# Gate-side weight sums of the seven-product FFN tiles formed by accumulating DMAs on the Pool queue, with the first tile's split steps reordered

A Trainium2 kernel in raw Bass, reviewed for correctness before it was run.

## The reference

~~~python
import jax, jax.numpy as jnp
from jax import lax
import numpy as np
D_MODEL = 1024
BATCH = 1
SEQ = 512
DEPTH = 2
MEM_LEN = 256
D_FF = ((8 * D_MODEL // 3 + 255) // 256) * 256
D_MIX = D_MODEL
W_A = 3 * D_MIX // 8
W_B = 3 * D_MIX // 8
W_C = D_MIX - W_A - W_B
RG_BLOCK = 64
RG_HEADS = W_A // RG_BLOCK
RG_CONV_K = 4
RG_C = 8.0
GLA_HEADS = 4
GLA_DV = W_B // GLA_HEADS
GLA_DK = GLA_DV // 2
GLA_RANK = 16
GLA_TAU = 16.0
GLA_CHUNK = 64
CONV_K = 31
CONV_GROUPS = 4
XA_HEADS = 4
XA_HEAD_DIM = D_MODEL // XA_HEADS
ALPHA = (2.0 * DEPTH) ** 0.25
BETA = (8.0 * DEPTH) ** -0.25
EPS = 1e-5
SPLIT_SIZES = (W_A, W_A, GLA_HEADS * GLA_DK, GLA_HEADS * GLA_DK, W_B, W_B, GLA_RANK, 2 * W_C)
N_IN_COLS = 2 * W_A + 2 * GLA_HEADS * GLA_DK + 2 * W_B + GLA_RANK + 2 * W_C
kernel_name = "hybrid_rglru_gla_conformer_deepnorm"
def layer_norm(x, g, b):
    xf = x.astype(jnp.float32)
    mu = jnp.mean(xf, axis=-1, keepdims=True)
    var = jnp.mean(jnp.square(xf - mu), axis=-1, keepdims=True)
    y = (xf - mu) * lax.rsqrt(var + EPS)
    return (y * g + b).astype(x.dtype)
def swiglu(x, w_in, w_out):
    gate, up = jnp.split(x @ w_in, 2, axis=-1)
    return (jax.nn.silu(gate) * up) @ w_out
def causal_dwconv(x, w, b):
    k, c = w.shape
    y = lax.conv_general_dilated(x, w[:, None, :].astype(x.dtype), window_strides=(1,),
                                 padding=[(k - 1, 0)],
                                 dimension_numbers=("NWC", "WIO", "NWC"),
                                 feature_group_count=c)
    return y + b
def split_cols(h):
    idx = []
    acc = 0
    for s in SPLIT_SIZES[:-1]:
        acc += s
        idx.append(acc)
    return jnp.split(h, idx, axis=-1)
def _lin_combine(left, right):
    a1, b1 = left
    a2, b2 = right
    return a1 * a2, a2 * b1 + b2
def rglru_group(xa, ya, conv_w, conv_b, w_r, b_r, w_i, b_i, lam):
    bsz, s, w = xa.shape
    xc = causal_dwconv(xa, conv_w, conv_b)
    xh = xc.reshape(bsz, s, RG_HEADS, RG_BLOCK)
    r = jax.nn.sigmoid(jnp.einsum("bshi,hij->bshj", xh, w_r).reshape(bsz, s, w) + b_r)
    i = jax.nn.sigmoid(jnp.einsum("bshi,hij->bshj", xh, w_i).reshape(bsz, s, w) + b_i)
    log_a = -RG_C * r.astype(jnp.float32) * jax.nn.softplus(-lam.astype(jnp.float32))
    a = jnp.exp(log_a)
    u = jnp.sqrt(-jnp.expm1(2.0 * log_a)) * (i * xc).astype(jnp.float32)
    _, h = lax.associative_scan(_lin_combine, (a, u), axis=1)
    return (h * jax.nn.gelu(ya.astype(jnp.float32))).astype(xa.dtype)
def gla_chunked(q, k, v, log_alpha):
    bsz, s, h, dk = q.shape
    dv = v.shape[-1]
    n = s // GLA_CHUNK
    q = (q * (dk ** -0.5)).reshape(bsz, n, GLA_CHUNK, h, dk)
    k = k.reshape(bsz, n, GLA_CHUNK, h, dk)
    v = v.reshape(bsz, n, GLA_CHUNK, h, dv)
    bcum = jnp.cumsum(log_alpha.reshape(bsz, n, GLA_CHUNK, h, dk), axis=2)
    b_last = bcum[:, :, -1:]
    q_dec = q * jnp.exp(bcum)
    k_inv = k * jnp.exp(-bcum)
    scores = jnp.einsum("bnihd,bnjhd->bnhij", q_dec, k_inv)
    causal = jnp.tril(jnp.ones((GLA_CHUNK, GLA_CHUNK), dtype=bool))
    scores = jnp.where(causal, scores, 0.0)
    o_intra = jnp.einsum("bnhij,bnjhe->bnihe", scores, v)
    k_tail = k * jnp.exp(b_last - bcum)
    u = jnp.einsum("bnchd,bnche->bnhde", k_tail, v)
    decay = jnp.exp(b_last[:, :, 0])
    def step(state, inp):
        dec, inc = inp
        return dec[..., None] * state + inc, state
    init = jnp.zeros((bsz, h, dk, dv), jnp.float32)
    _, s_prev = lax.scan(step, init, (jnp.moveaxis(decay, 1, 0), jnp.moveaxis(u, 1, 0)))
    s_prev = jnp.moveaxis(s_prev, 0, 1)
    o_inter = jnp.einsum("bnihd,bnhde->bnihe", q_dec, s_prev)
    return (o_intra + o_inter).reshape(bsz, s, h, dv)
def gla_group(q, k, v, g, lr, w_gate, b_gate, norm_g):
    bsz, s, _ = q.shape
    f32 = jnp.float32
    gate_pre = (lr @ w_gate + b_gate).astype(f32)
    log_alpha = (jax.nn.log_sigmoid(gate_pre) / GLA_TAU).reshape(bsz, s, GLA_HEADS, GLA_DK)
    o = gla_chunked(q.astype(f32).reshape(bsz, s, GLA_HEADS, GLA_DK),
                    k.astype(f32).reshape(bsz, s, GLA_HEADS, GLA_DK),
                    v.astype(f32).reshape(bsz, s, GLA_HEADS, GLA_DV), log_alpha)
    o = o * lax.rsqrt(jnp.mean(jnp.square(o), axis=-1, keepdims=True) + EPS) * norm_g
    o = o.reshape(bsz, s, W_B) * jax.nn.silu(g.astype(f32))
    return o.astype(q.dtype)
def conformer_conv_group(c, dw_w, dw_b, gn_g, gn_b):
    bsz, s, _ = c.shape
    a, gate = jnp.split(c, 2, axis=-1)
    u = causal_dwconv(a * jax.nn.sigmoid(gate), dw_w, dw_b)
    uf = u.astype(jnp.float32).reshape(bsz, s, CONV_GROUPS, W_C // CONV_GROUPS)
    mu = jnp.mean(uf, axis=-1, keepdims=True)
    var = jnp.mean(jnp.square(uf - mu), axis=-1, keepdims=True)
    un = ((uf - mu) * lax.rsqrt(var + EPS)).reshape(bsz, s, W_C) * gn_g + gn_b
    return jax.nn.silu(un).astype(c.dtype)
def hybrid_mixer(x, w_in, rg_conv_w, rg_conv_b, rg_w_r, rg_b_r, rg_w_i, rg_b_i, rg_lambda,
                 gla_w_gate, gla_b_gate, gla_norm_g, cv_dw_w, cv_dw_b, cv_gn_g, cv_gn_b, w_out):
    xa, ya, q, k, v, g, lr, c = split_cols(x @ w_in)
    out_a = rglru_group(xa, ya, rg_conv_w, rg_conv_b, rg_w_r, rg_b_r, rg_w_i, rg_b_i, rg_lambda)
    out_b = gla_group(q, k, v, g, lr, gla_w_gate, gla_b_gate, gla_norm_g)
    out_c = conformer_conv_group(c, cv_dw_w, cv_dw_b, cv_gn_g, cv_gn_b)
    return jnp.concatenate([out_a, out_b, out_c], axis=-1) @ w_out
def memory_cross_attn(x, mem, w_q, w_kv, w_o):
    bsz, s, _ = x.shape
    m = mem.shape[1]
    q = (x @ w_q).reshape(bsz, s, XA_HEADS, XA_HEAD_DIM)
    k, v = jnp.split(mem @ w_kv, 2, axis=-1)
    k = k.reshape(bsz, m, XA_HEADS, XA_HEAD_DIM)
    v = v.reshape(bsz, m, XA_HEADS, XA_HEAD_DIM)
    scores = jnp.einsum("bshd,bmhd->bhsm", q, k).astype(jnp.float32) * (XA_HEAD_DIM ** -0.5)
    p = jax.nn.softmax(scores, axis=-1).astype(x.dtype)
    o = jnp.einsum("bhsm,bmhd->bshd", p, v).reshape(bsz, s, D_MODEL)
    return o @ w_o
def setup_inputs(seed: int = 0) -> dict:
    key = jax.random.key(seed)
    ks = iter(jax.random.split(key, 64))
    def nrm(shape, scale):
        return jax.random.normal(next(ks), shape, jnp.float32) * scale
    def gain(shape):
        return 1.0 + nrm(shape, 0.02)
    L = DEPTH
    u = jax.random.uniform(next(ks), (L, W_A), jnp.float32, minval=0.9, maxval=0.999)
    s_a = u ** (1.0 / RG_C)
    rg_lambda = jnp.log(s_a) - jnp.log1p(-s_a)
    xa_w_kv = jnp.concatenate([nrm((L, D_MODEL, D_MODEL), D_MODEL ** -0.5),
                               nrm((L, D_MODEL, D_MODEL), BETA * D_MODEL ** -0.5)], axis=-1)
    return {
        "x": nrm((BATCH, SEQ, D_MODEL), 1.0),
        "mem": nrm((BATCH, MEM_LEN, D_MODEL), 1.0),
        "ffn1_w_in": nrm((L, D_MODEL, 2 * D_FF), D_MODEL ** -0.5),
        "ffn1_w_out": nrm((L, D_FF, D_MODEL), BETA * D_FF ** -0.5),
        "ln1_g": gain((L, D_MODEL)),
        "ln1_b": nrm((L, D_MODEL), 0.02),
        "mix_w_in": nrm((L, D_MODEL, N_IN_COLS), D_MODEL ** -0.5),
        "rg_conv_w": nrm((L, RG_CONV_K, W_A), RG_CONV_K ** -0.5),
        "rg_conv_b": nrm((L, W_A), 0.01),
        "rg_w_r": nrm((L, RG_HEADS, RG_BLOCK, RG_BLOCK), RG_BLOCK ** -0.5),
        "rg_b_r": nrm((L, W_A), 0.01),
        "rg_w_i": nrm((L, RG_HEADS, RG_BLOCK, RG_BLOCK), RG_BLOCK ** -0.5),
        "rg_b_i": nrm((L, W_A), 0.01),
        "rg_lambda": rg_lambda,
        "gla_w_gate": nrm((L, GLA_RANK, GLA_HEADS * GLA_DK), GLA_RANK ** -0.5),
        "gla_b_gate": nrm((L, GLA_HEADS * GLA_DK), 0.01),
        "gla_norm_g": gain((L, GLA_DV)),
        "cv_dw_w": nrm((L, CONV_K, W_C), CONV_K ** -0.5),
        "cv_dw_b": nrm((L, W_C), 0.01),
        "cv_gn_g": gain((L, W_C)),
        "cv_gn_b": nrm((L, W_C), 0.02),
        "mix_w_out": nrm((L, D_MIX, D_MODEL), BETA * D_MIX ** -0.5),
        "ln2_g": gain((L, D_MODEL)),
        "ln2_b": nrm((L, D_MODEL), 0.02),
        "xa_w_q": nrm((L, D_MODEL, D_MODEL), D_MODEL ** -0.5),
        "xa_w_kv": xa_w_kv,
        "xa_w_o": nrm((L, D_MODEL, D_MODEL), BETA * D_MODEL ** -0.5),
        "ln3_g": gain((L, D_MODEL)),
        "ln3_b": nrm((L, D_MODEL), 0.02),
        "ffn2_w_in": nrm((L, D_MODEL, 2 * D_FF), D_MODEL ** -0.5),
        "ffn2_w_out": nrm((L, D_FF, D_MODEL), BETA * D_FF ** -0.5),
        "ln4_g": gain((L, D_MODEL)),
        "ln4_b": nrm((L, D_MODEL), 0.02),
    }
def reference(x, mem, ffn1_w_in, ffn1_w_out, ln1_g, ln1_b, mix_w_in, rg_conv_w, rg_conv_b,
              rg_w_r, rg_b_r, rg_w_i, rg_b_i, rg_lambda, gla_w_gate, gla_b_gate, gla_norm_g,
              cv_dw_w, cv_dw_b, cv_gn_g, cv_gn_b, mix_w_out, ln2_g, ln2_b, xa_w_q, xa_w_kv,
              xa_w_o, ln3_g, ln3_b, ffn2_w_in, ffn2_w_out, ln4_g, ln4_b):
    for l in range(DEPTH):
        x = layer_norm(ALPHA * x + 0.5 * swiglu(x, ffn1_w_in[l], ffn1_w_out[l]), ln1_g[l], ln1_b[l])
        mix = hybrid_mixer(x, mix_w_in[l], rg_conv_w[l], rg_conv_b[l], rg_w_r[l], rg_b_r[l],
                           rg_w_i[l], rg_b_i[l], rg_lambda[l], gla_w_gate[l], gla_b_gate[l],
                           gla_norm_g[l], cv_dw_w[l], cv_dw_b[l], cv_gn_g[l], cv_gn_b[l],
                           mix_w_out[l])
        x = layer_norm(ALPHA * x + mix, ln2_g[l], ln2_b[l])
        x = layer_norm(ALPHA * x + memory_cross_attn(x, mem, xa_w_q[l], xa_w_kv[l], xa_w_o[l]),
                       ln3_g[l], ln3_b[l])
        x = layer_norm(ALPHA * x + 0.5 * swiglu(x, ffn2_w_in[l], ffn2_w_out[l]), ln4_g[l], ln4_b[l])
    return x
_drawn_inputs = setup_inputs
def setup_inputs(seed=0):
    import zlib
    import numpy as np
    out = dict(_drawn_inputs(seed))
    spreads = {}
    factors = {'rg_conv_b': 6.127,
     'rg_b_r': 8.0,
     'rg_b_i': 8.0,
     'gla_w_gate': 2.94,
     'gla_b_gate': 8.0,
     'gla_norm_g': 8.0,
     'cv_dw_b': 8.0,
     'cv_gn_g': 8.0,
     'cv_gn_b': 8.0}
    for name, (base, spread) in spreads.items():
        noise = np.random.default_rng([zlib.crc32(name.encode()), seed]).standard_normal(out[name].shape)
        drawn = base * np.exp(spread * noise) if base else spread * noise
        out[name] = __import__('jax').numpy.asarray(drawn.astype(out[name].dtype))
    for name, factor in factors.items():
        out[name] = (out[name] * factor).astype(out[name].dtype)
    return out
~~~

## The kernel before

This version passed the check below.

Parts that the change does not touch are left out, as marked.

~~~python
import itertools
import concourse.bass as bass
from concourse import mybir
from contextlib import ExitStack
F32 = mybir.dt.float32
F32R = mybir.dt.float32r
U32 = mybir.dt.uint32
ALU = mybir.AluOpType
ACT = mybir.ActivationFunctionType
AX = mybir.AxisListType
LAYERS = 2
SEQ = 512
D = 1024
MEM = 256
D_FF = 2816
P = 128
KT = D // P
FT = D_FF // P
TT = SEQ // P
ALPHA = (2.0 * LAYERS) ** 0.25
EPS = 1e-5
W_A, W_B, W_C = 384, 384, 256
AT, CT = W_A // P, W_C // P
RG_K, CONV_K = 4, 31
HEADS, DK, DV, RANK, CHUNK = 4, 48, 96, 16, 64
NCHUNK = SEQ // CHUNK
LR_ROW = DV
DVT = 3
MIXK = AT + HEADS + CT
MIXT = AT + DVT + CT
XH, XD = 4, 256
XSCALE = XD ** -0.5
UNITS = 12
RAW, SPLIT = 4, 2
S_IN = (0, 119)
S_OUT = (44, 163)
S_MIX, S_K, S_MIXOUT, S_V, S_Q, S_AO = 60, 79, 87, 95, 103, 111
SLOTS = 179
V_SLOT = 11
MIX_SLOTS, MEM_SLOT = 19, 16
SEVEN_FROM, SEVEN_TO = 5, 14
SEVENS = SEVEN_TO - SEVEN_FROM
QUARTER = KT // 2 * P
def by_seven(s):
    return any(a + 2 * SEVEN_FROM <= s < a + 2 * SEVEN_TO for a in S_IN)
def is_gate(s):
    return (s - S_IN[s >= S_IN[1]]) % 2 == 0
def seven(layer, f, p):
# ... lines 49 to 59 left out
TOTAL = LAYERS * SLOTS
PLAIN = [0, *itertools.accumulate(int(not by_seven(i % SLOTS)) for i in range(TOTAL))]
# ... lines 62 to 65 left out
HALF = SEQ // 2
HALVES = (slice(0, HALF), slice(HALF, SEQ))
BY_HALVES = (True, False, True, True)
WHOLE = (KT - 1, KT, KT - 2, KT - 1)
Z_BASE, ZS = (0, 9, 17, 27), 36
SUM_BASE, SUMS = (0, 8, 16, 24), 32
HALF_BASE, HALF_TILES = (0, 0, 1, 3), 4
G_BASE, GROUPS = (0, 2, 3, 5), 7
X_BASE, XS = (0, 16, 24, 40), 56
# ... lines 75 to 80 left out
ROW, PITCH = SEQ + 2, SEQ + 64
RAW_NORMS = (0, 2, 3)
PART_BASE, PARTS = {0: 0, 2: 9, 3: 19}, 28
# ... lines 84 to 106 left out
V_LN = 0
V_CW = 64
V_CB = V_CW + RG_K * AT
V_BR = V_CB + AT
V_BI = V_BR + AT
V_LAM = V_BI + AT
V_BG = V_LAM + AT
V_NG = V_BG + 2
V_DW = V_NG + 1
V_DB = V_DW + CONV_K * CT
V_GG = V_DB + CT
V_GB = V_GG + CT
NV = V_GB + CT
VECTOR_LOADS = 4 + HEADS
C_ID, C_B64, C_MASK, C_START, C_AVG = 0, 128, 256, 384, 896
C_ONE = C_O96 = C_START
NC_ = 897
MIX_STEPS = [("xa", 0, 0, None), ("xa", 1, 1, None), ("xa", 2, 0, None),
             ("cg", 0, 1, None), ("ca", 0, 2, None), ("k", 0, 0, ("xa", 2)),
             ("k", 1, 1, ("cg", 0)), ("q", 0, 0, ("k", 0)), ("q", 1, 1, ("k", 1)),
             ("cg", 1, 0, ("q", 0)), ("ca", 1, 3, None), ("g", 0, 1, ("q", 1)),
             ("g", 1, 0, ("cg", 1)), ("g", 2, 1, ("g", 0)), ("ya", 0, 0, ("g", 1)),
             ("ya", 1, 1, ("g", 2)), ("ya", 2, 0, ("ya", 0))]
MIX_SLOT = {(k, i): n if n < V_SLOT else n + 2 for n, (k, i, _, _) in enumerate(MIX_STEPS)}
MIX_BANK = {(k, i): b for k, i, b, _ in MIX_STEPS}
BANK_FREE = {(k, i): w for k, i, _, w in MIX_STEPS}
MIX_TILES = [(k, i, None, None) for k, n in (("xa", 3), ("ya", 3), ("k", 2), ("q", 2), ("g", 4),
                                             ("ca", 2), ("cg", 2)) for i in range(n)]
MIX_AT = {(k, i): n for n, (k, i, _, _) in enumerate(MIX_TILES)}
def pieces(s):
    if S_MIXOUT <= s < S_V:
        return 2 + HEADS
    if s - S_MIX == MIX_SLOT["k", 0]:
        return 3
    return HEADS if s - S_MIX in [MIX_SLOT["g", j] for j in range(DVT)] else 1
def raw_count(n):
    return 16 * sum(pieces(i % SLOTS) for i in range(n % RAW, n + 1, RAW))
EVAC = ([("xa", 2), ("cg", 0), ("k", 0), ("k", 1), ("q", 0), ("q", 1),
         ("cg", 1)] + [("v", t) for t in range(4)] +
        [("g", 0), ("g", 1), ("g", 2), ("ya", 0), ("ya", 1), ("ya", 2)])
EVACS = len(EVAC)
EV = {e: n + 1 for n, e in enumerate(EVAC)}
MIX_ORDER = [("r", 0), ("r", 1), ("r", 2), ("h", 0), ("h", 1), ("h", 2), ("h", 3),
             ("c", 0), ("c", 1)]
MIXED = [("r", 0), ("r", 1), ("r", 2), ("h", 0), ("h", 1), ("h", 2), ("c", 0), ("c", 1)]
CONV_BANK = (2, 3)
SHORT_BANK = 3
V_BANK = (2, 0)
U_SPACE = 1088
SHIFT = U_SPACE + KT * MEM - 6 * SEQ
U_BANK = (6, 7, 4, 5)
KEY_BANK = (1, 0, 5, 6)
def q_bank(m):
    return m % 2 if m else 2
AO_BANK = (0, 1, 2, 3, 0, 1, 2, 3)
def hybrid_decoder(nc, x_in, mem_in, consts_in, vecs_in, mats_in, w_in1, w_out1, w_in2, w_out2,
                   w_mix, w_v, w_mixout, w_kv, w_q, w_o, out):
    ctx = ExitStack()
    with ctx:
        def sb(name, shape, dt=F32):
            return ctx.enter_context(nc.sbuf_tensor(name, shape, dt))
        def sem(name):
            return ctx.enter_context(nc.semaphore(name))
# ... lines 170 to 179 left out
        def in_raw(j):
            with ExitStack() as part:
                part.enter_context(nc.sbuf_tensor(f"before_spare{j}", [P, j * UNITS * P + 2 * QUARTER],
                                                  F32))
                return part.enter_context(nc.sbuf_tensor(f"spare{j}", [P, QUARTER], F32R))[:, :]
# ... lines 185 to 193 left out
        with ExitStack() as part:
            h_hi = part.enter_context(nc.sbuf_tensor("h_hi", [P, FT, SEQ], F32R))
            h_lo = part.enter_context(nc.sbuf_tensor("h_lo", [P, FT, SEQ], F32R))
        with ExitStack() as part:
            tmp = part.enter_context(nc.sbuf_tensor("tmp", [P, 2 * FT * SEQ], F32))
        def overlay(name, at, shape):
            with ExitStack() as part:
                part.enter_context(nc.sbuf_tensor("before_" + name, [P, at], F32))
                return part.enter_context(nc.sbuf_tensor(name, shape, F32R))
# ... lines 203 to 220 left out
        region_end = ctx.enter_context(nc.sbuf_tensor("region", [P, 2 * FT * SEQ], F32))
        psum = ctx.enter_context(nc.psum_tensor("psum", [P, 8, SEQ], F32))
        act_hi, act_lo = acts_hi[:, :, 0:SEQ], acts_lo[:, :, 0:SEQ]
        RAW_Z = {0: (acts_hi, acts_lo), 2: (z2_hi, z2_lo), 3: (acts_hi, acts_lo)}
        NORMED = {0: (x0_hi, x0_lo), 1: (act_hi, act_lo), 2: (act_hi, act_lo), 3: (x3_hi, x3_lo)}
# ... lines 226 to 255 left out
        XA_W, U_W = SEQ + RG_K - 1, SEQ + CONV_K - 1
# ... lines 257 to 259 left out
        XC = [tile(6 + t) for t in range(AT)]
        RR = [tile(9 + t) for t in range(AT)]
        II = [tile(12 + t) for t in range(AT)]
        EE = [tile(15 + t) for t in range(AT)]
        TH = [xa_pad[:, t, 0:SEQ] for t in range(AT)]
        CC = [tile(18 + t) for t in range(CT)]
        SQ = [u_pad[:, t, 0:SEQ] for t in range(CT)]
        KK = [tile(20 + t) for t in range(2)]
        QQ = [tile(22 + t) for t in range(2)]
        CU = [tile(24 + t) for t in range(2)]
        EB = [tile(26 + t) for t in range(2)]
        GP = [tile(28 + t) for t in range(2)]
        KI = [tile(30 + t) for t in range(2)]
# ... lines 273 to 275 left out
        SCORES = [tiles_of(37, 2), work[:, 0:2, :].rearrange("p t s -> p (t s)")]
        SC = [SCORES[h // 2][:, h % 2 * SEQ:(h % 2 + 1) * SEQ] for h in range(HEADS)]
        state = tmp[:, 39 * SEQ + SHIFT:39 * SEQ + SHIFT + (NCHUNK - 1) * 2 * DV].rearrange(
            "p (n g e) -> p n g e", n=NCHUNK - 1, g=2)
        GG = [tmp[:, 42 * SEQ:43 * SEQ], tmp[:, 43 * SEQ:44 * SEQ], tile(20)]
        YA = EE
        OO = [tile(9), tile(10), tile(11)]
        OSQ = [tile(24), tile(25), tile(26)]
# ... lines 284 to 287 left out
        t_sum = tmp[:, (FT + 6) * SEQ:(FT + 14) * SEQ].rearrange("p (j k s) -> p j k s", j=4,
                                                                 k=KT // 2)
        def raw_unit(n, u, count=1):
            return raw[:, n % RAW, u * QUARTER:(u + count) * QUARTER]
        def units(of, layer, f, r, u, count=1):
            return of[:, (ring(layer, S_IN[f]) + r) % SPLIT, u * QUARTER:(u + count) * QUARTER]
        def last_unit(layer, f, low):
            return spare[(layer * SLOTS + S_IN[f] + 1 + 2 * low) % RAW]
        def seven_banks(p):
            return (4, 5, 6) if p % 2 == 0 else (0, 1, 7)
# ... lines 298 to 304 left out
        x_loaded = [sem(f"x_loaded{part}") for part in range(4)]
        vectors_loaded, mem_loaded = sem("vectors_loaded"), sem("mem_loaded")
        raw_loaded = [sem(f"raw_loaded{j}") for j in range(RAW)]
        w_hi_made = sem("w_hi_made")
        slot_split = sem("slot_split")
        slot_multiplied = sem("slot_multiplied")
        eps_set, block32_set = sem("eps_set"), sem("block32_set")
        x_hi_made = sem("x_hi_made")
        x_split = sem("x_split")
        sums_made = sem("sums_made")
        unit_hi_made, unit_split = sem("unit_hi_made"), sem("unit_split")
        token_sums, token_sum_hi, token_sum_split = (sem("token_sums"), sem("token_sum_hi"),
                                                     sem("token_sum_split"))
        product_done, product_kept = sem("product_done"), sem("product_kept")
        gate_added, h_hi_made = sem("gate_added"), sem("h_hi_made")
        gate_silu = sem("gate_silu")
        h_made = sem("h_made")
        h_split = sem("h_split")
        z_added = sem("z_added")
# ... lines 324 to 379 left out
        def parameters(queue, layer):
            queue.dma_start(vecs[:, :], vecs_in[bass.ds(layer, 1)].rearrange(
                "a p n -> (a p) n")).then_inc(vectors_loaded, 16)
            m = mats_in[bass.ds(layer, 1)].rearrange("a p n -> (a p) n")
            queue.dma_start(mats[:, 0:2 * AT * P], m[:, 0:2 * AT * P]).then_inc(vectors_loaded, 16)
            queue.dma_start(mats[0:DK, 2 * AT * P:],
                          m[0:DK, 2 * AT * P:]).then_inc(vectors_loaded, 16)
            queue.dma_start(mats[DK:CHUNK, 2 * AT * P:],
                          m[LR_ROW:LR_ROW + RANK, 2 * AT * P:]).then_inc(vectors_loaded, 16)
            gain = vecs_in[bass.ds(layer, 1)].rearrange("a p n -> (a p) n")[0:DV, V_NG:V_NG + 1]
            for h in range(HEADS):
                queue.dma_start(norm_gain[h * 32:(h + 1) * 32, :].rearrange("i (j n) -> i j n", n=1),
# ... lines 392 to 395 left out
        def _(sp):
            def begin(layer, s):
                n = layer * SLOTS + s
                if n >= RAW and by_seven((n - RAW) % SLOTS):
                    gate = is_gate((n - RAW) % SLOTS)
                    sp.wait_ge(unit_split, 4 * seven_of(n - RAW) + (3 if gate else 4))
                elif n >= RAW:
                    sp.wait_ge(slot_split, plain(n - RAW + 1))
                return raw[:, n % RAW, 0:slot_width(s)], raw_loaded[n % RAW]
            def rows(dram, n):
                return dram[bass.ds(n, 1)].rearrange("a p n -> (a p) n")
            def by_tile(t):
                return t.rearrange("p (k c) -> p k c", c=P)
            def load(dram, layer, s, i, per_layer):
                to, loaded = begin(layer, s)
                src = rows(dram, layer * per_layer + i)
                sp.dma_start(to, src).then_inc(loaded, 16)
            def stage(dram, layer, s0, n, per_layer=None, first=0):
                for i in range(n):
                    load(dram, layer, s0 + i, first + i, per_layer or n)
            def load_x(part):
                sp.dma_start(x[:, 2 * part:2 * part + 2, :],
                             x_in[:, 2 * part:2 * part + 2, :]).then_inc(x_loaded[part], 16)
            def mix_tile(layer, kind, i):
                return rows(w_mix, layer * len(MIX_TILES) + MIX_AT[kind, i])
            def first_keys(layer, s):
                to, loaded = begin(layer, s)
                to, key, low = by_tile(to), by_tile(mix_tile(layer, "k", 0)), by_tile(
                    mix_tile(layer, "g", 0))
                sp.dma_start(to[:, :, 0:DK], key[:, :, 0:DK]).then_inc(loaded, 16)
                sp.dma_start(to[:, :, CHUNK:P], key[:, :, CHUNK:P]).then_inc(loaded, 16)
                sp.dma_start(to[:, :, DK:CHUNK],
                             low[:, :, LR_ROW:LR_ROW + RANK]).then_inc(loaded, 16)
            def head_gates(layer, s, j):
                to, loaded = begin(layer, s)
                for h in range(HEADS):
                    sp.dma_start(by_tile(to)[:, :, h * 32:(h + 1) * 32],
                                 by_tile(mix_tile(layer, "g", h))[:, :, j * 32:(j + 1) * 32]
                                 ).then_inc(loaded, 16)
            def mixed_weights(layer, s, m):
                to, loaded = begin(layer, s)
                src = rows(w_mixout, layer * KT + m)
                sp.dma_start(to[:, 0:AT * P], src[:, 0:AT * P]).then_inc(loaded, 16)
                for h in range(HEADS):
                    sp.dma_start(by_tile(to[h * 32:(h + 1) * 32, AT * P:(AT + DVT) * P]),
                                 src[0:DV, (AT + h) * P:(AT + h + 1) * P].rearrange(
                                     "(j i) c -> i j c", j=DVT)).then_inc(loaded, 16)
                sp.dma_start(to[:, (AT + DVT) * P:MIXT * P],
                             src[:, (AT + HEADS) * P:MIXK * P]).then_inc(loaded, 16)
            for layer in range(0, LAYERS):
                if layer == 0:
# ... lines 447 to 451 left out
                else:
                    stage(w_in1, layer, S_IN[0], 16, 44)
                    sp.wait_ge(x_hi_made, x_count(layer - 1, 3, KT - 1, 1))
                    sp.wait_ge(raw_lo_made, raw_part(layer - 1, 3, KT - 1, 1))
                    sp.wait_ge(half_biased, (raw_norm(layer - 1, 3) + 1) * KT)
                    parameters(sp, layer)
                    stage(w_in1, layer, S_IN[0] + 16, 28, 44, 16)
                stage(w_out1, layer, S_OUT[0], 16)
                for s in range(MIX_SLOTS):
# ... lines 461 to 463 left out
                    if s == MEM_SLOT:
                        sp.wait_ge(rg_scanned, layer * AT + AT)
                        sp.dma_start(mem_raw, mem_in).then_inc(mem_loaded, 16)
                    kind, i = MIX_STEPS[s if s < V_SLOT else s - 2][0:2]
                    if (kind, i) == ("k", 0):
# ... lines 469 to 481 left out
            for k in range(0, KT, 2):
                sp.wait_ge(x_finished, k + 2)
                sp.dma_start(out[:, k:k + 2, HALVES[0]],
                             x[:, k:k + 2, HALVES[0]]).then_inc(out_stored, 16)
            for k in range(0, KT, 2):
                sp.wait_ge(x_finished, KT + k // 2 + 1)
                if k < 4:
                    sp.wait_ge(x_odd_by_pool, k // 2 + 1)
                else:
                    sp.wait_ge(x_odd_by_dve, k // 2 - 1)
                sp.dma_start(out[:, k:k + 2, HALVES[1]],
                             x[:, k:k + 2, HALVES[1]]).then_inc(out_stored, 16)
            sp.wait_ge(out_stored, 128)
        @block.gpsimd
        def _(pool):
            def split(layer, s):
                n = layer * SLOTS + s
                pool.wait_ge(w_hi_made, plain(n + 1))
                width = slot_width(s)
                nc.gpsimd.tensor_tensor(w_lo[:, n % SPLIT, 0:width], raw[:, n % RAW, 0:width],
                                        w_hi[:, n % SPLIT, 0:width].bitcast(F32),
                                        ALU.subtract).then_inc(slot_split, 1)
            def split_x(layer, n, h, k):
                cols = HALVES[h]
                hi, lo = NORMED[n]
                pool.wait_ge(x_hi_made, x_count(layer, n, k + 1, h))
                nc.gpsimd.tensor_tensor(lo[:, k:k + 2, cols], x[:, k:k + 2, cols],
                                        hi[:, k:k + 2, cols].bitcast(F32),
                                        ALU.subtract).then_inc(x_split, 2)
            def half_bias(layer, n, k):
                c = V_LN + 16 * n + KT + k
                nc.gpsimd.tensor_scalar(x[:, k, HALVES[1]], x[:, k, HALVES[1]], vecs[:, c:c + 1],
                                        None, ALU.add).then_inc(half_biased, 1)
            def after_norm(layer, s, x_layer, n):
# ... lines 516 to 519 left out
                split(layer, s + 2)
                pool.wait_ge(x_split, x_count(x_layer, n, KT - 1, 1))
                split(layer, s + 3)
                if n == 0:
# ... lines 524 to 533 left out
                split(layer, s + 7)
            def bias(layer, k):
                c = V_LN + 16 + KT + k
                pool.wait_ge(x_split, x_count(layer, 1, KT - 1))
                nc.gpsimd.tensor_scalar(x[:, k, :], x[:, k, :], vecs[:, c:c + 1], None,
                                        ALU.add).then_inc(x_biased, 1)
            def slots(layer, s0, s1):
                for s in range(s0, s1):
                    split(layer, s)
            for layer in range(0, LAYERS):
                if layer == 0:
                    slots(layer, 0, 2)
                else:
                    after_norm(layer, 0, layer - 1, 3)
                slots(layer, 8 if layer else 2, S_IN[0] + 2 * SEVEN_FROM)
                slots(layer, S_IN[0] + 2 * SEVEN_TO, S_MIX)
                after_norm(layer, S_MIX, layer, 0)
                slots(layer, S_MIX + 8, S_K + 2)
                for k in range(AT):
                    split(layer, S_K + 2 + k)
                    pool.wait_ge(mixed_hi, layer * MIXT + k + 1)
                    nc.gpsimd.tensor_tensor(act_lo[:, k, :], mixed_tile(k),
                                            act_hi[:, k, :].bitcast(F32),
                                            ALU.subtract).then_inc(mixed_split, 1)
                slots(layer, S_K + 2 + AT, S_Q + 2)
                for k in range(KT):
                    bias(layer, k)
                    if k < KT - 2:
                        split(layer, S_Q + 2 + k)
                slots(layer, S_AO, S_IN[1])
                after_norm(layer, S_IN[1], layer, 2)
                slots(layer, S_IN[1] + 8, S_IN[1] + 2 * SEVEN_FROM)
                slots(layer, S_IN[1] + 2 * SEVEN_TO, SLOTS)
            m = work[:, 2, HALVES[0]].rearrange("p (a s) -> p a s", a=1).to_broadcast([P, 2, HALF])
            pool.wait_ge(last_copied, 1)
            pool.wait_ge(z_added, z_count(LAYERS - 1, 3, KT))
            for k in range(2, KT, 2):
                nc.gpsimd.tensor_tensor(x[:, k:k + 2, HALVES[1]], x[:, k:k + 2, HALVES[1]], m,
                                        ALU.subtract).then_inc(last_centered, 1)
            for k in (1, 3):
                pool.wait_ge(last_normed, k // 2 + 1)
                c = V_LN + 16 * 3 + k
                nc.gpsimd.tensor_scalar(x[:, k, HALVES[1]], x[:, k, HALVES[1]], vecs[:, c:c + 1],
                                        vecs[:, c + 8:c + 9], ALU.mult,
                                        ALU.add).then_inc(x_odd_by_pool, 1)
        @block.tensor
        def _(pe):
# ... lines 581 to 588 left out
            def hi_ready(layer, s):
                pe.wait_ge(w_hi_made, plain(layer * SLOTS + s + 1))
            def slot_ready(layer, s):
                pe.wait_ge(slot_split, plain(layer * SLOTS + s + 1))
            def tile_of(layer, s, o, operand, n, start=True, stop=True, hi_arrived=None,
                        lo_arrived=None):
# ... lines 595 to 774 left out
            def seven_products(layer, f, p):
# ... lines 776 to 783 left out
                def token_sum(j):
                    pe.wait_ge(token_sum_split, 4 * (2 * layer + f) + j + 1)
                    return t_hi[:, j, :, :], t_lo[:, j, :, :]
                pe.wait_ge(h_made, layer * (2 * FT) + f * FT + i - 1)
                pe.wait_ge(unit_split, 4 * c + 1)
                product(to_all, *weights_of(0, 0), *x_quarter(first, a), True)
# ... lines 790 to 803 left out
            def ffn(layer, f, n):
                base = layer * (2 * FT) + f * FT
                def pair(i):
# ... lines 807 to 813 left out
                    elif i >= 2:
                        pe.wait_ge(gate_silu, base + i - 1)
                        pe.wait_ge(h_made, base + i - 1)
                    if raw and not f and i == 3:
                        pe.wait_ge(x_returned, 2 * layer)
# ... lines 819 to 836 left out
                for m in range(KT - 1):
                    if m >= 2:
                        pe.wait_ge(z_added, z_count(layer, n, m - 2))
                    for r in range(2):
                        pe.wait_ge(h_split, base + (r + 1) * FT // 2)
                        tile_of(layer, S_OUT[f] + 2 * m + r, bank(out_bank(layer, f, m)),
                                hidden(r), FT // 2,
# ... lines 844 to 883 left out
            def mixer(layer):
                E = layer * EVACS
# ... lines 886 to 1192 left out
        def _(act):
            A = nc.scalar.activation
# ... lines 1195 to 1198 left out
            def w_hi_of(n):
                if n >= SPLIT and by_seven((n - SPLIT) % SLOTS):
                    gate = is_gate((n - SPLIT) % SLOTS)
                    act.wait_ge(product_done, 7 * seven_of(n - SPLIT) + (3 if gate else 6))
                elif n >= SPLIT:
                    act.wait_ge(slot_multiplied, plain(n - SPLIT + 1))
                if n < TOTAL:
                    act.wait_ge(raw_loaded[n % RAW], raw_count(n))
                    width = slot_width(n % SLOTS)
                    A(w_hi[:, n % SPLIT, 0:width], raw[:, n % RAW, 0:width],
# ... lines 1209 to 1333 left out
            def unit_hi(layer, f, p, u):
                c, n = seven(layer, f, p), layer * SLOTS + S_IN[f] + 2 * (SEVEN_FROM + p)
                if p:
                    act.wait_ge(product_done, 7 * (c - 1) + (2, 3, 6, 7)[u])
                elif u < 3:
                    act.wait_ge(slot_multiplied, plain(n - 1 if u < 2 else n))
                if u == 0:
                    act.wait_ge(raw_loaded[(n + 1) % RAW], raw_count(n + 1))
                    o, source = units(w_hi, layer, f, 0, 0, 2), raw_unit(n + 1, 0, 2)
                elif u == 1:
                    act.wait_ge(sums_made, 4 * c + 3)
                    o, source = units(w_hi, layer, f, 0, 2), raw_unit(n + 1, 0)
                elif u == 2:
                    act.wait_ge(sums_made, 4 * c + 2)
                    o, source = units(w_hi, layer, f, 1, 0, 3), raw_unit(n, 0, 3)
                else:
                    act.wait_ge(sums_made, 4 * c + 4)
                    o, source = last_unit(layer, f, 0), raw_unit(n + 1, 1)
                A(o, source, ACT.Copy).then_inc(unit_hi_made, 1)
            def seven_products(layer, f, p):
                c, i = seven(layer, f, p), SEVEN_FROM + p
                base = layer * (2 * FT) + f * FT
                first_plain = layer * SLOTS + S_IN[f] + 2 * SEVEN_TO
                to_up, to_all, to_gate = [psum[:, b, 0:HALF] for b in seven_banks(p)]
                last = p == SEVENS - 1
                def keep(name, source, done):
                    act.wait_ge(product_done, 7 * c + done)
                    A(kept(name), source, ACT.Copy).then_inc(product_kept, 1)
                def hidden_hi(i):
                    act.wait_ge(h_made, base + i + 1)
                    A(h_hi[:, i, :], work[:, 2, :], ACT.Copy).then_inc(h_hi_made, 1)
                if p:
                    act.wait_ge(gate_added, c)
                keep("p1", to_all, 1)
                if p:
                    hidden_hi(i - 1)
                if not last:
                    unit_hi(layer, f, p + 1, 0)
                keep("p16", to_all, 3)
                keep("p7", to_gate, 4)
                if last:
                    w_hi_of(first_plain)
                else:
                    unit_hi(layer, f, p + 1, 1)
                keep("p165", to_all, 5)
                if last:
                    w_hi_of(first_plain + 1)
                else:
                    unit_hi(layer, f, p + 1, 2)
                act.wait_ge(gate_added, c + 1)
                A(work[:, 0, :], work[:, 0, :], ACT.Silu).then_inc(gate_silu, 1)
                if last:
                    hidden_hi(i)
                else:
                    unit_hi(layer, f, p + 1, 3)
            def returned(n, parts):
                for part in parts:
# ... lines 1391 to 1393 left out
            def ffn(layer, f, n):
                base = layer * (2 * FT) + f * FT
                s0 = layer * SLOTS + S_IN[f]
                raw = norm_of(layer, f)
                for i in range(FT):
                    if i == SEVEN_FROM:
                        for p in range(SEVENS):
                            seven_products(layer, f, p)
                    if SEVEN_FROM <= i < SEVEN_TO:
                        continue
                    if raw and i == 0:
                        act.wait_ge(raw_normed, raw_norm(*raw) + 1)
                        A(work[:, 0, :], work[:, 0, :], ACT.Silu,
                          bias=sums[:, 1:2]).then_inc(gate_silu, 1)
                        continue
                    if i == SEVEN_FROM - 1:
                        unit_hi(layer, f, 0, 0)
                        unit_hi(layer, f, 0, 1)
                    else:
                        w_hi_of(s0 + 2 * i + SPLIT)
                    if i >= 2:
                        act.wait_ge(h_made, base + i - (i != SEVEN_TO))
                    if raw and not f and i == 1:
                        act.wait_ge(x_split, x_count(*raw, KT - 1, 1))
                        returned(3, range(0, 4))
                    A(work[:, i % 2, :], bank(hidden_bank(layer, f, i, 0)),
                      ACT.Silu).then_inc(gate_silu, 1)
                    if i == SEVEN_FROM - 1:
                        unit_hi(layer, f, 0, 2)
                        unit_hi(layer, f, 0, 3)
                    else:
                        w_hi_of(s0 + 2 * i + 1 + SPLIT)
                    if raw and not f and i == 1:
                        returned(3, range(4, 8)).then_inc(x_returned, 1)
                    if i == 2:
                        for j in range(4):
                            act.wait_ge(token_sums, 4 * (2 * layer + f) + j + 1)
                            A(t_hi[:, j, :, :], t_sum[:, j, :, :],
                              ACT.Copy).then_inc(token_sum_hi, 1)
                    if f == 0 and i in (15, 16):
                        decay_rates(layer, i - 15)
                root_table()
                s0 = layer * SLOTS + S_OUT[f]
                for m in range(KT - 1):
                    for r in range(2):
# ... lines 1439 to 1682 left out
        def _(dve):
            V = nc.vector
# ... lines 1685 to 1697 left out
            def done(layer, s):
                dve.wait_ge(slot_multiplied, plain(layer * SLOTS + s + 1))
            def raw_lo(layer, n, m, h, cols):
                c = V_LN + 16 * n
# ... lines 1702 to 1876 left out
            def sums_of_tokens(layer, f):
# ... lines 1878 to 1894 left out
                for j in range(4):
                    dve.wait_ge(token_sum_hi, 4 * (2 * layer + f) + j + 1)
                    V.tensor_tensor(t_lo[:, j, :, :], t[j], t_hi[:, j, :, :].bitcast(F32),
                                    ALU.subtract).then_inc(token_sum_split, 1)
            def unit_lo(layer, f, p, u):
                c, n = seven(layer, f, p), layer * SLOTS + S_IN[f] + 2 * (SEVEN_FROM + p)
                if u == 0:
                    o, hi = [units(w, layer, f, 0, 0, 2) for w in (w_lo, w_hi)]
                    source = raw_unit(n + 1, 0, 2)
                elif u == 1:
                    o, hi = [units(w, layer, f, 0, 2) for w in (w_lo, w_hi)]
                    source = raw_unit(n + 1, 0)
                elif u == 2:
                    o, hi = [units(w, layer, f, 1, 0, 3) for w in (w_lo, w_hi)]
                    source = raw_unit(n, 0, 3)
                else:
                    o, hi = last_unit(layer, f, 1), last_unit(layer, f, 0)
                    source = raw_unit(n + 1, 1)
                dve.wait_ge(unit_hi_made, 4 * c + u + 1)
                V.tensor_tensor(o, source, hi.bitcast(F32), ALU.subtract).then_inc(unit_split, 1)
            def weight_sums(layer, f, p):
                n = layer * SLOTS + S_IN[f] + 2 * (SEVEN_FROM + p)
                dve.wait_ge(raw_loaded[n % RAW], raw_count(n))
                V.tensor_tensor(raw_unit(n, 2), raw_unit(n, 0), raw_unit(n + 1, 0),
                                ALU.add).then_inc(sums_made, 1)
                dve.drain()
                V.tensor_tensor(raw_unit(n, 0), raw_unit(n, 0), raw_unit(n, 1),
                                ALU.add).then_inc(sums_made, 1)
                dve.drain()
                V.tensor_tensor(raw_unit(n + 1, 0), raw_unit(n + 1, 0), raw_unit(n, 0),
                                ALU.add).then_inc(sums_made, 1)
                dve.drain()
                V.tensor_tensor(raw_unit(n + 1, 1), raw_unit(n + 1, 1), raw_unit(n + 1, 0),
                                ALU.add).then_inc(sums_made, 1)
            def seven_products(layer, f, p):
                c, i = seven(layer, f, p), SEVEN_FROM + p
                base = layer * (2 * FT) + f * FT
                to_up, to_all, to_gate = [psum[:, b, 0:HALF] for b in seven_banks(p)]
                up_bank = seven_banks(p)[0]
                gate, h = work[:, 0, :], work[:, 2, :]
                more = p < SEVENS - 1
                if more:
                    unit_lo(layer, f, p + 1, 0)
                    weight_sums(layer, f, p + 1)
                    unit_lo(layer, f, p + 1, 1)
                dve.wait_ge(product_done, 7 * c + 2)
                dve.wait_ge(product_kept, 4 * c + 1)
                V.tensor_tensor(to_up, to_up, kept("p1"), ALU.add)
                dve.wait_ge(product_kept, 4 * c + 4)
                V.tensor_tensor(gate[:, HALVES[1]], kept("p7"), kept("p165"), ALU.subtract)
                dve.wait_ge(product_done, 7 * c + 6)
                V.tensor_tensor(gate[:, HALVES[0]], to_gate, kept("p16"),
                                ALU.subtract).then_inc(gate_added, 1)
                if more:
                    unit_lo(layer, f, p + 1, 2)
                dve.wait_ge(product_done, 7 * c + 7)
                dve.wait_ge(gate_silu, base + i + 1)
                dve.drain()
                V.tensor_tensor(h.rearrange("p (a s) -> p a s", a=2),
                                gate.rearrange("p (a s) -> p a s", a=2),
                                psum[:, up_bank:up_bank + 2, HALVES[0]],
                                ALU.mult).then_inc(h_made, 1)
                if more:
                    unit_lo(layer, f, p + 1, 3)
                dve.wait_ge(h_hi_made, c + 1)
                V.tensor_tensor(h_lo[:, i, :], h, h_hi[:, i, :].bitcast(F32),
                                ALU.subtract).then_inc(h_split, 1)
            def ffn(layer, f, n):
                base = layer * (2 * FT) + f * FT
                raw = norm_of(layer, f)
                if raw:
                    normed_sums(*raw, 0, work[:, 0, :]).then_inc(raw_normed, 1)
                    half_lo(*raw)
                    normed_sums(*raw, 1, work[:, 3, :])
                    dve.drain()
                for i in range(FT):
                    if i == SEVEN_FROM:
                        unit_lo(layer, f, 0, 2)
                        unit_lo(layer, f, 0, 3)
                        for p in range(SEVENS):
                            seven_products(layer, f, p)
                    if SEVEN_FROM <= i < SEVEN_TO:
                        continue
                    if i == SEVEN_FROM - 1:
                        unit_lo(layer, f, 0, 0)
                        weight_sums(layer, f, 0)
                        unit_lo(layer, f, 0, 1)
                    h, hi, lo = work[:, 2 + i % 2, :], h_hi[:, i, :], h_lo[:, i, :]
                    done(layer, S_IN[f] + 2 * i + 1)
                    dve.wait_ge(gate_silu, base + i + 1)
                    if i == SEVEN_TO:
                        dve.drain()
                    if raw and i == 0:
                        V.scalar_tensor_tensor(h, work[:, 3, :], sums[:, 3:4], work[:, 0, :],
                                               ALU.add, ALU.mult).then_inc(h_made, 1)
                    else:
                        V.tensor_tensor(h, work[:, i % 2, :], bank(hidden_bank(layer, f, i, 1)),
                                        ALU.mult).then_inc(h_made, 1)
                    dve.drain()
                    V.tensor_copy(hi, h)
# ... lines 1995 to 2036 left out
            def mixer(layer):
                E = layer * EVACS
# ... lines 2039 to 2284 left out
def kernel(**inputs):
# ... lines 2286 to 2289 left out
    L = LAYERS
# ... lines 2291 to 2373 left out
    args = [nc.dram_tensor(n, t.shape, mybir.dt.from_np(t.dtype), kind="ExternalInput").ap()
            for n, t in arrays.items()]
    out = nc.dram_tensor("out", (P, KT, SEQ), F32, kind="ExternalOutput").ap()
# ... lines 2377 to 2381 left out
~~~

## The change

The seven-product tiles need two sums in the gate slot: gate half plus gate half, and gate half plus up half. For every tile but the first of an FFN, Sync now loads a second copy of the gate half into the slot's third unit, and Pool adds the other operands from DRAM with accumulating DMAs. This leaves the vector engine only the two up-side sums per tile. The first tile keeps its sums on the vector engine, but its sums and splits are spread differently around the last plain tile so that fewer of them stand in a row.

~~~diff
--- before.py
+++ after.py
@@ -132,16 +132,25 @@
 BANK_FREE = {(k, i): w for k, i, _, w in MIX_STEPS}
 MIX_TILES = [(k, i, None, None) for k, n in (("xa", 3), ("ya", 3), ("k", 2), ("q", 2), ("g", 4),
                                              ("ca", 2), ("cg", 2)) for i in range(n)]
 MIX_AT = {(k, i): n for n, (k, i, _, _) in enumerate(MIX_TILES)}
+def added_by_dma(s):
+    return by_seven(s) and s - S_IN[s >= S_IN[1]] >= 2 * SEVEN_FROM + 2
 def pieces(s):
+    if added_by_dma(s):
+        return 2 if is_gate(s) else 1
     if S_MIXOUT <= s < S_V:
         return 2 + HEADS
     if s - S_MIX == MIX_SLOT["k", 0]:
         return 3
     return HEADS if s - S_MIX in [MIX_SLOT["g", j] for j in range(DVT)] else 1
 def raw_count(n):
     return 16 * sum(pieces(i % SLOTS) for i in range(n % RAW, n + 1, RAW))
+def sums_count(n):
+    return 32 * sum(added_by_dma(i % SLOTS) and is_gate(i % SLOTS)
+                    for i in range(n % RAW, n + 1, RAW))
+def by_vector(c, j):
+    return 2 * (c + (c + SEVENS - 1) // SEVENS) + (j - 2 if c % SEVENS else j)
 EVAC = ([("xa", 2), ("cg", 0), ("k", 0), ("k", 1), ("q", 0), ("q", 1),
          ("cg", 1)] + [("v", t) for t in range(4)] +
         [("g", 0), ("g", 1), ("g", 2), ("ya", 0), ("ya", 1), ("ya", 2)])
 EVACS = len(EVAC)
@@ -310,8 +319,9 @@
         slot_multiplied = sem("slot_multiplied")
         eps_set, block32_set = sem("eps_set"), sem("block32_set")
         x_hi_made = sem("x_hi_made")
         x_split = sem("x_split")
+        sums_added = [sem(f"sums_added{j}") for j in range(RAW)]
         sums_made = sem("sums_made")
         unit_hi_made, unit_split = sem("unit_hi_made"), sem("unit_split")
         token_sums, token_sum_hi, token_sum_split = (sem("token_sums"), sem("token_sum_hi"),
                                                      sem("token_sum_split"))
@@ -409,8 +419,11 @@
             def load(dram, layer, s, i, per_layer):
                 to, loaded = begin(layer, s)
                 src = rows(dram, layer * per_layer + i)
                 sp.dma_start(to, src).then_inc(loaded, 16)
+                if added_by_dma(s) and is_gate(s):
+                    sp.dma_start(raw_unit(layer * SLOTS + s, 2),
+                                 src[:, 0:QUARTER]).then_inc(loaded, 16)
             def stage(dram, layer, s0, n, per_layer=None, first=0):
                 for i in range(n):
                     load(dram, layer, s0 + i, first + i, per_layer or n)
             def load_x(part):
@@ -539,14 +552,27 @@
                                         ALU.add).then_inc(x_biased, 1)
             def slots(layer, s0, s1):
                 for s in range(s0, s1):
                     split(layer, s)
+            def gate_sums(layer, f):
+                dram = (w_in1, w_in2)[f]
+                for p in range(1, SEVENS):
+                    i = SEVEN_FROM + p
+                    n = layer * SLOTS + S_IN[f] + 2 * i
+                    gate, up = [dram[bass.ds(layer * 2 * FT + 2 * i + g, 1)].rearrange(
+                        "a p n -> (a p) n") for g in range(2)]
+                    pool.wait_ge(raw_loaded[n % RAW], raw_count(n))
+                    nc.gpsimd.dma_start(raw_unit(n, 0), gate[:, QUARTER:2 * QUARTER],
+                                        accum_op=ALU.add).then_inc(sums_added[n % RAW], 16)
+                    nc.gpsimd.dma_start(raw_unit(n, 2), up[:, 0:QUARTER],
+                                        accum_op=ALU.add).then_inc(sums_added[n % RAW], 16)
             for layer in range(0, LAYERS):
                 if layer == 0:
                     slots(layer, 0, 2)
                 else:
                     after_norm(layer, 0, layer - 1, 3)
                 slots(layer, 8 if layer else 2, S_IN[0] + 2 * SEVEN_FROM)
+                gate_sums(layer, 0)
                 slots(layer, S_IN[0] + 2 * SEVEN_TO, S_MIX)
                 after_norm(layer, S_MIX, layer, 0)
                 slots(layer, S_MIX + 8, S_K + 2)
                 for k in range(AT):
@@ -562,8 +588,9 @@
                         split(layer, S_Q + 2 + k)
                 slots(layer, S_AO, S_IN[1])
                 after_norm(layer, S_IN[1], layer, 2)
                 slots(layer, S_IN[1] + 8, S_IN[1] + 2 * SEVEN_FROM)
+                gate_sums(layer, 1)
                 slots(layer, S_IN[1] + 2 * SEVEN_TO, SLOTS)
             m = work[:, 2, HALVES[0]].rearrange("p (a s) -> p a s", a=1).to_broadcast([P, 2, HALF])
             pool.wait_ge(last_copied, 1)
             pool.wait_ge(z_added, z_count(LAYERS - 1, 3, KT))
@@ -1340,15 +1367,18 @@
                 if u == 0:
                     act.wait_ge(raw_loaded[(n + 1) % RAW], raw_count(n + 1))
                     o, source = units(w_hi, layer, f, 0, 0, 2), raw_unit(n + 1, 0, 2)
                 elif u == 1:
-                    act.wait_ge(sums_made, 4 * c + 3)
+                    act.wait_ge(sums_made, by_vector(c, 3))
                     o, source = units(w_hi, layer, f, 0, 2), raw_unit(n + 1, 0)
                 elif u == 2:
-                    act.wait_ge(sums_made, 4 * c + 2)
+                    if p:
+                        act.wait_ge(sums_added[n % RAW], sums_count(n))
+                    else:
+                        act.wait_ge(sums_made, by_vector(c, 2))
                     o, source = units(w_hi, layer, f, 1, 0, 3), raw_unit(n, 0, 3)
                 else:
-                    act.wait_ge(sums_made, 4 * c + 4)
+                    act.wait_ge(sums_made, by_vector(c, 4))
                     o, source = last_unit(layer, f, 0), raw_unit(n + 1, 1)
                 A(o, source, ACT.Copy).then_inc(unit_hi_made, 1)
             def seven_products(layer, f, p):
                 c, i = seven(layer, f, p), SEVEN_FROM + p
@@ -1363,11 +1393,15 @@
                     act.wait_ge(h_made, base + i + 1)
                     A(h_hi[:, i, :], work[:, 2, :], ACT.Copy).then_inc(h_hi_made, 1)
                 if p:
                     act.wait_ge(gate_added, c)
+                else:
+                    act.wait_ge(h_made, base + i - 1)
                 keep("p1", to_all, 1)
                 if p:
                     hidden_hi(i - 1)
+                else:
+                    unit_hi(layer, f, 0, 3)
                 if not last:
                     unit_hi(layer, f, p + 1, 0)
                 keep("p16", to_all, 3)
                 keep("p7", to_gate, 4)
@@ -1407,9 +1441,8 @@
                           bias=sums[:, 1:2]).then_inc(gate_silu, 1)
                         continue
                     if i == SEVEN_FROM - 1:
                         unit_hi(layer, f, 0, 0)
-                        unit_hi(layer, f, 0, 1)
                     else:
                         w_hi_of(s0 + 2 * i + SPLIT)
                     if i >= 2:
                         act.wait_ge(h_made, base + i - (i != SEVEN_TO))
@@ -1418,10 +1451,10 @@
                         returned(3, range(0, 4))
                     A(work[:, i % 2, :], bank(hidden_bank(layer, f, i, 0)),
                       ACT.Silu).then_inc(gate_silu, 1)
                     if i == SEVEN_FROM - 1:
+                        unit_hi(layer, f, 0, 1)
                         unit_hi(layer, f, 0, 2)
-                        unit_hi(layer, f, 0, 3)
                     else:
                         w_hi_of(s0 + 2 * i + 1 + SPLIT)
                     if raw and not f and i == 1:
                         returned(3, range(4, 8)).then_inc(x_returned, 1)
@@ -1911,16 +1944,21 @@
                     o, hi = last_unit(layer, f, 1), last_unit(layer, f, 0)
                     source = raw_unit(n + 1, 1)
                 dve.wait_ge(unit_hi_made, 4 * c + u + 1)
                 V.tensor_tensor(o, source, hi.bitcast(F32), ALU.subtract).then_inc(unit_split, 1)
-            def weight_sums(layer, f, p):
+            def gate_sums(layer, f, p):
                 n = layer * SLOTS + S_IN[f] + 2 * (SEVEN_FROM + p)
                 dve.wait_ge(raw_loaded[n % RAW], raw_count(n))
+                dve.wait_ge(raw_loaded[(n + 1) % RAW], raw_count(n + 1))
                 V.tensor_tensor(raw_unit(n, 2), raw_unit(n, 0), raw_unit(n + 1, 0),
                                 ALU.add).then_inc(sums_made, 1)
                 dve.drain()
                 V.tensor_tensor(raw_unit(n, 0), raw_unit(n, 0), raw_unit(n, 1),
                                 ALU.add).then_inc(sums_made, 1)
+            def up_sums(layer, f, p):
+                n = layer * SLOTS + S_IN[f] + 2 * (SEVEN_FROM + p)
+                if p:
+                    dve.wait_ge(sums_added[n % RAW], sums_count(n))
                 dve.drain()
                 V.tensor_tensor(raw_unit(n + 1, 0), raw_unit(n + 1, 0), raw_unit(n, 0),
                                 ALU.add).then_inc(sums_made, 1)
                 dve.drain()
@@ -1934,9 +1972,9 @@
                 gate, h = work[:, 0, :], work[:, 2, :]
                 more = p < SEVENS - 1
                 if more:
                     unit_lo(layer, f, p + 1, 0)
-                    weight_sums(layer, f, p + 1)
+                    up_sums(layer, f, p + 1)
                     unit_lo(layer, f, p + 1, 1)
                 dve.wait_ge(product_done, 7 * c + 2)
                 dve.wait_ge(product_kept, 4 * c + 1)
                 V.tensor_tensor(to_up, to_up, kept("p1"), ALU.add)
@@ -1968,18 +2006,19 @@
                     normed_sums(*raw, 1, work[:, 3, :])
                     dve.drain()
                 for i in range(FT):
                     if i == SEVEN_FROM:
-                        unit_lo(layer, f, 0, 2)
                         unit_lo(layer, f, 0, 3)
                         for p in range(SEVENS):
                             seven_products(layer, f, p)
                     if SEVEN_FROM <= i < SEVEN_TO:
                         continue
                     if i == SEVEN_FROM - 1:
+                        gate_sums(layer, f, 0)
                         unit_lo(layer, f, 0, 0)
-                        weight_sums(layer, f, 0)
+                        up_sums(layer, f, 0)
                         unit_lo(layer, f, 0, 1)
+                        unit_lo(layer, f, 0, 2)
                     h, hi, lo = work[:, 2 + i % 2, :], h_hi[:, i, :], h_lo[:, i, :]
                     done(layer, S_IN[f] + 2 * i + 1)
                     dve.wait_ge(gate_silu, base + i + 1)
                     if i == SEVEN_TO:
~~~

## The check

The check is the build for the chip, then a run in the instruction-level simulator with its race detector on. The run must end, and the outputs must be finite and agree with the reference within bounds. The ways it can end:

A. it passes
B. a data race: two accesses to the same memory (SBUF, PSUM or DRAM) that nothing orders, a PSUM bank conflict among them
C. a semaphore race: a wait that different increments can meet, or an increment or clear that is not ordered with a wait and can change what the wait sees
D. deadlock or hang: instructions wait on each other for ever, whether the build finds the cycle, the simulator stops, or the run times out
E. NaN or inf turns up in an output or on the way
F. wrong values: finite, but they differ from the reference by more than the check allows
G. a read of memory that was never written or still holds another tile's data, or an access out of bounds
H. the build refuses the kernel: no space, an operand or instruction that the hardware rules do not allow, or a check of the builder such as low-precision accumulation
I. the chip stops the program with an error

## The review, before the run

**Arithmetic.** The old code made unit 2 = g0+u0, then unit 0 = g0+g1.
- Sync now loads `raw_unit(..., 2)` with `src[:, 0:QUARTER]`, which is g0. Pool adds `up[:, 0:QUARTER]` there and `gate[:, QUARTER:2 * QUARTER]` into unit 0. The operands are the same, in fp32.
- Row `layer * 2 * FT + 2 * i + g` matches the loader's `layer * per_layer + i` with 44 rows per layer.
- Both sides are [128, 512] fp32, with no cast. The Trainium skill's DMA page ties accumulation to the GpSimd queue, which is the queue used.

**Gate slot (`raw`, units 0 to 2).** Each hand-off is ordered.
- Load before accumulate: Pool waits `raw_loaded[n % RAW]` at `raw_count(n)`. `pieces` is now 2 for these gate slots, so the wait covers both loads.
- Accumulate before readers: ACT's u=2 and DVE's `up_sums` both wait `sums_count(n)`, 32 per gate slot for two DMAs of 16. Nothing waits on a partial value.
- The two accumulates touch disjoint units, and nobody reads the slot between load and sums.
- Reuse: `begin` waits `unit_split` at 4c+3. That follows DVE's u=2 split, which follows ACT's u=2 and `up_sums`. The next load and next accumulate on that ring position are therefore ordered after every wait on `raw_loaded` and `sums_added`.

**Spare units.** `last_unit` lives in unit 2 of odd-offset (up) slots. The new load goes to even-offset (gate) slots. SLOTS=179 and S_IN[1]=119 shift both parities together, so they never meet. Wide 1408-column slots at that ring position were split several ring turns earlier.

**`sums_made`.** p=0 gives 4 increments and p>0 gives 2.
- Before tile c the total is 2c+2·ceil(c/9), which is `2 * (c + (c + SEVENS - 1) // SEVENS)`.
- c=0 waits at 2, 3, 4. c=1 starts at 4 and waits 5 and 6. c=8 starts at 18. c=9 starts at 20 and waits 22, 23, 24. These match.

**First tile, deadlock.**
- ACT order is u0, Silu(4), u1, u2, keep p1, u3, then u0 of p=1. DVE order is gate sums, lo0, up sums, lo1, lo2, h(4), lo3, then p=0.
- lo1 and lo2 need ACT past Silu(4). Silu(4) needs only h(2) and the gate product, whose wait is still inside u0.
- u2 needs PE's up slot of i=4, which needs h(2).
- u3 comes after product 1, which needs only `unit_split` 4c+1.
- `unit_hi_made` and `unit_split` keep the order u0 to u3. No cycle.

**First tile, races.**
- `gate_sums` now runs before lo0 and no longer inherits ACT's up-slot wait. The added `raw_loaded[(n + 1) % RAW]` wait closes that.
- `up_sums` overwrites the up slot only after lo0, hence after ACT's u0 read.
- The drain at the head of `up_sums` orders its read of unit 0 after the DVE gate sum. lo3 sees the fourth sum through ACT's u3 wait.
- `kept` presumably reuses work rows of i=3. ACT has already waited for the third sum, issued after i=3 on DVE, and also gets the new `h_made` wait.
- `unit_split` 4c+3 now precedes h(4). PE's p=0 products use banks 4, 5, 6. The explicit `h_made` wait (i=3 done) follows the same two-tile rule as `pair`, so i=4's banks should be disjoint. `hidden_bank` is not shown, so this is inferred.

**Pool progress.** Before `gate_sums`, Pool has split every slot that the loads of p=0 and p=1 wait for. Later gate loads depend on DVE, ACT, PE and Pool's own earlier accumulates, and apart from the accumulates Pool owes nobody anything until slot S_IN+28. In layer 1 its `half_bias` work comes earlier, so Sync's mid-stage wait is met.

**Least trusted place.** The accumulating `nc.gpsimd.dma_start(..., accum_op=ALU.add)` into SBUF: builder acceptance and descriptor scratch in a nearly full SBUF cannot be seen here. After it comes the unseen bank map behind the earlier u=2 split.

Chances: A 84%, B 5%, C 2%, D 3%, E 0.5%, F 2%, G 0.5%, H 2.5%, I 0.5%.

Forecast: A.

## The result

The version passed the check. It also gave the right result on a Trainium2 chip.

## Which parts matter

Each of these was run through the same check:

- the change without its part at lines 549 to 1350 (from `slots(layer, S_IN[0] + 2 * SEVEN_TO, S_MIX)`) of the kernel before: deadlocked ("DeadlockException: Deadlock detected! / simulate(): machine quiescent with 43 timeline(s) still parked — deadlock: /   core 0 I-15708: parked on SemWait { wait: SyncWait { sync_type: semaphore, id: 122, ant_name: Some("sums_made"), wait_mode: sem_ge_imm, wait_value: Some(7), wait_reg: None }, receive_overhead_ns: 8 }")

## Why

**What the changed parts rest on.** The values stay the same: g0 is loaded into unit 2 with `src[:, 0:QUARTER]`, and Pool adds u0 there and g1 into unit 0. These are the two sums that `weight_sums` used to form first. The order is carried by four hand-offs.

**Load before accumulate.** Pool waits `raw_loaded[n % RAW]` at `raw_count(n)`. `pieces` gives 2 for these gate slots, so both loads have landed. With `pieces` left at 1 the counts would be 16 short per gate slot, and the wait could pass with one load still in flight (not run).

**Accumulate before readers.** `sums_added` rises by 16 twice for each tile after an FFN's first. ACT's u=2 and DVE's `up_sums` wait for 32 per gate slot at that ring position. The next load of the same position waits in `begin` for `unit_split` at 4c+3. That split follows both readers, so no later accumulate can fill an earlier count.

**Counts of `sums_made`.** The first tile of an FFN raises it by 4, each other tile by 2. `by_vector` gives 2, 3, 4 for c=0, then 5 and 6 for c=1. After nine tiles the total is 4+8*2=20, and c=9 waits 22, 23, 24.

**First tile.** DVE's `gate_sums` now runs before `unit_lo(layer, f, 0, 0)`, so it no longer follows ACT's wait for the up slot. The added `dve.wait_ge(raw_loaded[(n + 1) % RAW], raw_count(n + 1))` takes that place. Without it, the sum could read the up slot before its load landed (not run). `up_sums` overwrites the up slot only after that split, which itself waits for ACT's read, and it opens with a drain.

**The run with a part left out.** That part holds both calls of Pool's `gate_sums` and the new waits in ACT's `unit_hi`. The function itself, the second loads and DVE's waits stay. In code order, DVE in `seven_products` with p=0 does `unit_lo(layer, f, p + 1, 0)` and then enters `up_sums`, where it waits for `sums_added`; no instruction raises it any more. ACT in its `seven_products` with p=0 passes `keep("p7", to_gate, 4)` and reaches `unit_hi(layer, f, p + 1, 1)`, whose restored wait is `4 * c + 3`, that is 7 for c=1. This matches the printed `sums_made` wait with `wait_value: Some(7)`. The count stands at 4, since the remaining increments come after DVE's wait.

By the counts, the old wait alone would also hang (not run). If DVE were let through, the second tile would bring the count to 6, and DVE's next step, `unit_lo(..., 1)`, waits for ACT. So the accumulates and the renumbered waits belong together. DVE's parked wait is counted here; the tool line printed names only `sums_made`.

**Not settled.** That run removes calls and waits at once and cannot tell which alone would hang. No run isolates the extra `raw_loaded` wait, the new `act.wait_ge(h_made, base + i - 1)` or the drain. The latter `h_made` wait may be covered already, since PE waits for the same count before the product. `hidden_bank` and the places of `kept` are in lines left out; for them the clean pass with the race detector is the evidence.

## On a chip

The version gave the right result on a Trainium2 chip, so nothing is open for that run. The Trainium skill's page on DMA bandwidth and descriptors says that an accumulating DMA reads its destination and writes it later with nothing holding the bytes between, so safety on the chip rests on the semaphore waits in the code. One right run does not measure how much timing margin there is elsewhere.

## The review in hindsight

The forecast was right. Two steps decided it. One followed each gate slot through load, accumulate, readers and reuse. The other counted `sums_made` with numbers: "c=1 starts at 4 and waits 5 and 6". The run with the Pool calls and ACT waits left out hung on 7 for exactly that second tile, which fits the count but does not test it, since by the code DVE stands at `sums_added` before it can add that tile's sums.

The review also found why the extra wait in DVE's `gate_sums` is there, by asking which order was inherited before the move.

One step was loose. It says that product 1 "needs only `unit_split` 4c+1". The code also has `pe.wait_ge(h_made, layer * (2 * FT) + f * FT + i - 1)`, which for i=5 asks for four tiles, so h of tile 3. DVE issues that before `gate_sums`, so the conclusion stands. The doubt about the builder accepting the accumulating DMA, and the doubt about the early u=2 split, were both closed by the pass.

## What to carry to other kernels

When work moves from one engine to another, recount every semaphore that the old engine raised, and renumber all its waiters together with the new producer. The run without the new producer and the new waits hung at the second tile. For an accumulating DMA, check that the load of its destination is fully counted before it, and that its full count is awaited before any other access of the same bytes, be it a reader, a reload or a second accumulate. When an instruction moves ahead of another, list the waits it used to inherit and look for an explicit one in their place.
